# A change to a kernel

A Trainium2 kernel in raw Bass. Each change is traced through the code before it is run; then its result is given, and at the end why.

## The inputs

From the reference program:

~~~python
D_MODEL = 1024
BATCH = 1
SEQ = 256
DEPTH = 2
HEAD_DIM = 64
MIX_WIDTH = D_MODEL
GROUP_WIDTH = MIX_WIDTH // 2
N_HEADS = GROUP_WIDTH // HEAD_DIM
CONV_WIDTH = 31
MOBA_BLOCK = 256
MOBA_TOPK = 3
MOBA_Q_CHUNK = 32
NSA_KV_HEADS = 2
NSA_KV_WIDTH = NSA_KV_HEADS * HEAD_DIM
NSA_CMP_LEN = 32
NSA_CMP_STRIDE = 16
NSA_CMP_HIDDEN = 256
NSA_SEL_BLOCK = 64
NSA_TOPN = 16
NSA_WINDOW = 512
NSA_Q_CHUNK = 64
NSA_FORCE = 1e4
SWA_KV_HEADS = 2
SWA_KV_WIDTH = SWA_KV_HEADS * HEAD_DIM
SWA_WINDOW = 128
BAND_Q_BLOCK = 128
EPS = 1e-6
NEG = -1e30
TINY = 1e-30
EVEN_SIZES = (GROUP_WIDTH, GROUP_WIDTH, GROUP_WIDTH, GROUP_WIDTH, GROUP_WIDTH, GROUP_WIDTH, GROUP_WIDTH)
ODD_SIZES = (GROUP_WIDTH, NSA_KV_WIDTH, NSA_KV_WIDTH, NSA_KV_WIDTH, NSA_KV_WIDTH, NSA_KV_WIDTH,
             NSA_KV_WIDTH, 3 * N_HEADS, GROUP_WIDTH, GROUP_WIDTH, SWA_KV_WIDTH, SWA_KV_WIDTH, GROUP_WIDTH)
EVEN_IN = sum(EVEN_SIZES)
ODD_IN = sum(ODD_SIZES)
CHUNK = 64
MIX_WIDTH_2 = D_MODEL
D_FF = 2816
def setup_inputs(seed=0):
    out = dict(first_inputs(seed))
    for name, value in second_inputs(seed + 1).items():
        if name != "x":
            out[name + "_2"] = value
    return out
def setup_inputs(seed=0):
    import zlib
    import numpy as np
    out = dict(_drawn_inputs(seed))
    spreads = {}
    factors = {'norm_g': 2.797,
     'a_conv_b': 2.84,
     'a_ln_g': 5.279,
     'a_ln_b': 6.472,
     'b_qnorm_g': 8.0,
     'b_knorm_g': 8.0,
     'c_qnorm_g': 8.0,
     'c_knorm_cmp_g': 43.163,
     'c_knorm_slc_g': 8.0,
     'c_knorm_win_g': 8.0,
     'c_pos_k': 8.0,
     'c_pos_v': 43.056,
     'c_k_b1': 8.0,
     'c_k_b2': 35.782,
     'c_v_b1': 42.148,
     'c_v_b2': 25.993,
     'd_qnorm_g': 8.0,
     'd_knorm_g': 8.0,
     'd_sinks': 47.624,
     'a0_2': 20.44,
     'k_k_2': 200.0,
     'ln_x_b_2': 200.0,
     'ffn1_norm_2': 7.391,
     'mix_norm_2': 2.989,
     'w_lora_up_2': 8.0,
     'a_lora_up_2': 4.396,
     'k_a_2': 8.0,
     'r_k_2': 3.867,
     'ln_x_w_2': 45.834,
     'ffn2_norm_2': 7.537}
    for name, (base, spread) in spreads.items():
        noise = np.random.default_rng([zlib.crc32(name.encode()), seed]).standard_normal(out[name].shape)
        drawn = base * np.exp(spread * noise) if base else spread * noise
        out[name] = jnp.asarray(drawn.astype(out[name].dtype))
    for name, factor in factors.items():
        out[name] = (out[name] * factor).astype(out[name].dtype)
    return out
~~~

## The kernel

This version passes the check below. Parts that the changes do not touch are left out, as marked.

~~~python
from contextlib import ExitStack
import numpy as np
import concourse.bass as bass
from concourse import mybir
ALU = mybir.AluOpType
ACT = mybir.ActivationFunctionType
F32 = mybir.dt.float32
F32R = mybir.dt.float32r
AX_X = mybir.AxisListType.X
P = 128
T = 256
D = 1024
KT = D // P
NTT = T // P
DFF = 2816
FT = DFF // P
HD = 64
NH = 8
# ... lines 19 to 21 left out
CH = 64
# ... lines 23 to 25 left out
RING = 3 * SS
# ... lines 27 to 31 left out
INV_STEPS = 5
class Columns:
    def __init__(self):
        self.at, self.n = {}, 0
    def add(self, name, width):
        self.at[name] = (self.n, width)
        self.n += width
PAR = Columns()
for _name, _w in [("g%d" % i, KT) for i in range(8)] + [
        ("conv_w", 4 * CONV), ("conv_b", 4), ("a_ln_g", 4), ("a_ln_b", 4), ("b_q", 1), ("b_k", 1),
        ("c_q", 1), ("c_cmp", 1), ("c_slc", 1), ("c_win", 1), ("d_q", 1), ("d_k", 1),
        ("pos_k", 16), ("pos_v", 16), ("k_b1", 2), ("v_b1", 2), ("k_b2", 1), ("k_w2", 128), ("v_w2", 128)]:
    PAR.add(_name, _w)
for _l in range(2):
    for _name, _w in [("mu", 14), ("w0", 4), ("a0", 4), ("k_k", 4), ("k_a", 4), ("r_k", 4), ("ln_w", 4),
                      ("ln_b", 4)]:
# ... lines 48 to 55 stand in the diff
def constants():
    c = np.zeros((P, CST.n), np.float32)
    def put(name, a):
        o, w = CST.at[name]
        c[:, o:o + w] = np.asarray(a, np.float64).reshape(P, w)
    i, j = np.arange(P)[:, None], np.arange(P)[None, :]
    same = lambda s: (i // s) == (j // s)
    put("ident", i == j)
    put("ones", np.ones((P, P)))
    put("blk", same(HD))
    put("BD", same(HD))
    put("swap", (i // HD == j // HD) & ((i % HD + HD // 2) % HD == j % HD))
# ... lines 68 to 80 stand in the diff
    cos, sin = np.cos(ang).T, np.sin(ang).T
    cosf = np.concatenate([cos, cos, cos, cos], 0)
    sinf = np.concatenate([-sin, sin, -sin, sin], 0)
    put("cosq", cosf), put("sinq", sinf), put("cosk", cosf * 0.125), put("sink", sinf * 0.125)
    lg = np.log(1.0 - np.power(2.0, -5.0 - np.arange(4, dtype=np.float64)))
    dm = np.zeros((P, 2, 2, P))
    for e in range(2):
        for jj in range(2):
            dm[:, e, jj, :] = np.where(same(CH), np.exp(lg[2 * jj + e] * np.abs(i - j)), 0.0)
    put("DM", dm)
    tok = np.arange(T) % CH
# ... lines 92 to 135 left out
    return np.take(a, idx, axis=axis)
# ... lines 137 to 182 left out
def parameters(x):
    p = np.zeros((P, PAR.n), np.float32)
    def put(name, a):
        o, w = PAR.at[name]
        p[:, o:o + w] = a.reshape(P, w)
    col = lambda v: v.reshape(-1, P).T
# ... lines 189 to 223 left out
def split_plan(kind):
    last = {}
    for n, (first, tiles, _) in enumerate(jobs_of(kind)):
# ... lines 227 to 231 left out
SPLIT = {kind: split_plan(kind) for kind in ("even", "odd", "mix")}
# ... lines 233 to 261 left out
def build(nc, x_in, stream, params, csts, bias_in, lora_in, final_g, vb2, sinks, out):
    ctx = ExitStack()
    with ctx:
        def sb(name, *shape):
            return ctx.enter_context(nc.sbuf_tensor(name, [P, *shape], F32))
        def flat(ap):
            return ap.rearrange("p a b -> p (a b)")
        names = {}
        def sem(name):
            if name not in names:
                names[name] = ctx.enter_context(nc.semaphore(name))
            return names[name]
        PS = ctx.enter_context(nc.psum_tensor("PS", [P, 8, 512], F32))
# ... lines 275 to 287 left out
        def cst(name, lo=0, n=None):
            o, w = CST.at[name]
            return CSTt[:, o + lo:o + (w if n is None else lo + n)]
        ident = cst("ident")
# ... lines 292 to 299 left out
        PROJ_END = 2 * (RING * D + KT * T)
        SPLIT_END = PROJ_END + 2 * SS * T
        place = [0]
        def at(*shape):
            n = int(np.prod(shape))
            o = place[0]
            place[0] = o + n
            assert o + n <= ARENA, o + n
            a = arena[:, o:o + n]
            if len(shape) == 1:
                return a
            letters = "abcdef"[:len(shape)]
            return a.rearrange(f"p ({' '.join(letters)}) -> p {' '.join(letters)}",
                               **{c: s for c, s in zip(letters, shape)})
        HTt = arena[:, SPLIT_END:SPLIT_END + KT * T].rearrange("p (k t) -> p k t", k=KT)
        S = at(4, SPAN)
# ... lines 316 to 321 left out
        place[0] = PROJ_END
        ZA = at(4, T)
# ... lines 324 to 333 left out
        ZB = at(4, T)
# ... lines 335 to 346 left out
        shared_end = place[0]
# ... lines 348 to 350 left out
        place[0] = shared_end
        Q2 = at(4, T)
        KSW = at(2, T)
        KD = at(T)
        X2 = at(2, 2, T)
        R = at(2, 16, 2, NCMP)
        place[0] = 0
# ... lines 358 to 366 stand in the diff
        STm = at(2, 2, 2, P)
# ... lines 368 to 374 stand in the diff
        shifted = at(2, T)
        chunk_end = at(4, NCH)
        wg = at(2, T)
        twd = at(T)
        sgd = at(T)
        kS, rS, vS = at(4, T), at(4, T), at(4, T)
        sw = at(4, T)
        aS = at(4, T)
        gS = at(4, T)
        kkr = at(4, T)
        csum = at(4, T)
        em = at(4, T)
        en = at(4, T)
        ep = at(4, T)
        qR, kR = at(2, T), at(2, T)
        Vret = at(NTT, 512)
# ... lines 391 to 402 stand in the diff
        RpT = rS
        Yl = kh
        FG = arena[:, SPLIT_END + KT * T:SPLIT_END + KT * T + D]
        def bc(ap, n):
            return ap.unsqueeze(2).broadcast_to([ap.shape[0], ap.shape[1], n])
        def rep(ap, n):
# ... lines 409 to 414 stand in the diff
            def __init__(self, eng, name):
                self.eng, self.sem, self.n = eng, sem(name), 0
            def __call__(self, ins):
                ins.then_inc(self.sem, 1)
# ... lines 419 to 426 left out
        def _(sp):
# ... lines 428 to 464 left out
            sp.wait_ge(sem("out_stored"), 16 * NTT)
# ... lines 466 to 470 left out
        def _(pool):
# ... lines 472 to 475 left out
            pool.wait_ge(sem("x_loaded"), 16 * NTT)
            pool.wait_ge(sem(f"w_loaded{NS - 1}"), 16)
            pool.dma_start(CSTt[:, CST_HEAD:], csts[:, CST_HEAD:]).then_inc(sem("const_loaded"), 16)
            pool.dma_start(FULL_BIAS.rearrange("p a b -> p (a b)"), bias_in[:, 0:NH * SPAN]).then_inc(sem("const_loaded"), 16)
            pool.dma_start(SINK, sinks.broadcast_to([P, NH])).then_inc(sem("const_loaded"), 16)
            pool.dma_start(VB2, vb2.broadcast_to([P, HD])).then_inc(sem("const_loaded"), 16)
# ... lines 482 to 494 left out
            pool.dma_start(FG, final_g.broadcast_to([P, D])).then_inc(sem("gain_loaded"), 16)
        @block.tensor
        def _(pe):
# ... lines 498 to 562 left out
            def attention(kind, qs, ks, cmp_step):
                units = attention_units(kind)
                u0, p0, n = UNIT0[kind], PAIR0[kind], len(units)
                for s in range(n + 3):
                    if s < n:
                        qn, j, e, kn, v, m, h, gate, pair, first, last = units[s]
                        rows = slice(e * HD, (e + 1) * HD)
# ... lines 570 to 586 left out
                    if 0 <= s - 3 < n:
                        v_ = s - 3
                        qn, j, e, kn, vc, m, h, gate, pair, first, last = units[v_]
# ... lines 590 to 722 left out
            def ffn(tr0, f0, n):
                def gate_up(i):
                    s = i % SS
                    for part in range(2):
                        if i == 0:
                            pe.wait_ge(sem("gu_lo"), 2 * f0 + part + 1)
# ... lines 729 to 771 left out
            def mixer(l, tr0, jb0, n):
# ... lines 773 to 802 left out
                pe.matmul(PS[:, 1, :], cst("swap"), flat(qR[:]), start=True, stop=True).then_inc(sem("rot_made"), 1)
                pe.matmul(PS[:, 2, :], cst("swap"), flat(kR[:]), start=True, stop=True).then_inc(sem("rot_made"), 1)
                pe.wait_ge(sem("g_copied"), l + 1)
                pe.wait_ge(sem("tilde_made"), l + 1)
                for i, src in enumerate((em, csum, en, vS)):
                    b = 4 + 2 * (i % 2)
                    if i >= 2:
                        pe.wait_ge(sem("tok_copied"), 4 * l + i - 1)
                    for c2 in range(NTT):
                        for j in range(4):
                            ins = pe.transpose(PS[:, b + c2, j * P:(j + 1) * P],
# ... lines 814 to 827 stand in the diff
                                           kW[:, j, c2 * P:(c2 + 1) * P], ident)
                ins.then_inc(sem("kw_made"), 1)
                pe.wait_ge(sem("kw_copied"), l + 1)
                pe.wait_ge(sem("st_masked"), 2 * l + 2)
                for c in range(3):
                    c2, q = c // 2, c % 2
                    b = (2, 3, 0)[c]
                    rows = slice(q * CH, (q + 1) * CH)
# ... lines 836 to 843 left out
                for e in range(2):
                    rows = slice(e * HD, (e + 1) * HD)
# ... lines 846 to 862 left out
                for j in range(2):
                    ins = pe.matmul(PS[:, 4 + j, :], cst("blk"), flat(sw[:, 2 * j:2 * j + 2, :]), start=True, stop=True)
# ... lines 865 to 867 left out
                prods = ((csum, em), (em, csum), (en, em), (csum, ep), (en, ep))
                for g in range(2):
                    cc = slice(g * P, (g + 1) * P)
                    for i, (lhs, rhs) in enumerate(prods):
                        m = 5 * g + i
                        b = 4 + 2 * (m % 2)
                        if m == 1:
# ... lines 875 to 964 stand in the diff
                    for c in range(1, 4):
                        ins = pe.matmul(PS[:, 2 + j // 2, (j % 2) * T + c * CH:(j % 2) * T + (c + 1) * CH],
                                        Sst3[:, c - 1, j, :], RpT[:, j, c * CH:(c + 1) * CH], start=True, stop=True)
                ins.then_inc(sem("ys_made"), 1)
                pe.wait_ge(sem("y_sum_made"), l + 1)
                for j in range(2):
                    ins = pe.matmul(PS[:, 4 + j, :], cst("blk"), flat(Yl[:, 2 * j:2 * j + 2, :]), start=True, stop=True)
# ... lines 972 to 993 left out
        def _(act):
# ... lines 995 to 997 left out
            def rstd(n):
                act.preload_act_table_set("natural_log_exp_and_others")
                for t in range(NTT):
                    if n:
                        act.wait_ge(sem("x_made"), 4 * (n - 1) + 2 * t + 2)
                    elif t == 0:
                        act.wait_ge(sem("x_loaded"), 16 * NTT)
# ... lines 1005 to 1010 left out
            def hT_split(n):
                for i in range(4):
                    act.wait_ge(sem("hT_made"), 4 * n + i + 1)
                    half, cols = slice(4 * (i % 2), 4 * (i % 2) + 4), slice((i // 2) * P, (i // 2 + 1) * P)
                    act.activation(Hh[:, half, cols], HTt[:, half, cols], ACT.Copy).then_inc(sem("hT_hi"), 1)
            now = {}
            def split_to(count):
                tiles, last, _ = SPLIT[now["kind"]]
                for q in range(now["done"], count):
                    tile = 3 * now["tr0"] + tiles[q]
                    act.wait_ge(sem(f"w_loaded{tile // 3 % NS}"), 16 * (tile // 3 // NS + 1))
                    if q >= RING:
                        act.wait_ge(sem("job_made"), now["jb0"] + last[tiles[q - RING]] + 1)
                    act.activation(Wh[:, q % RING], Wr[:, tile % (3 * NS)], ACT.Copy).then_inc(sem("tile_hi"), 1)
# ... lines 1025 to 1040 left out
            def square_and_copy(jb0, hn0, n, i, dst, width=512):
                ps = job_made(jb0, n)
                act.activation(sq[:, i, 0:width], ps[:, 0:width], ACT.Square).then_inc(sem("sq_made"), 1)
                act.activation(dst, ps[:, 0:width], ACT.Copy).then_inc(sem("job_out"), 1)
            def inv_root(dst, src, scale, bias=None, out_scale=None):
                done.wait(done(act.activation(dst, src, ACT.Ln, scale=scale, bias=cst("eps") if bias is None else bias)))
# ... lines 1047 to 1074 left out
            def even_layer(jb0, hn0):
# ... lines 1076 to 1081 left out
                for n in range(4, 8):
                    dst = Q1 if n < 6 else K1
                    j = 2 * (n % 2)
                    square_and_copy(jb0, hn0, n, n - 4, flat(dst[:, j:j + 2, :]))
                for n in range(8, 10):
                    act.activation(V[:, n - 8, :], job_made(jb0, n), ACT.Copy).then_inc(sem("job_out"), 1)
                act.preload_act_table_set("natural_log_exp_and_others")
                headnorms("even", hn0, range(4))
                for n in range(10, 14):
                    dst = ZB if n < 12 else ZA
                    j = 2 * (n % 2)
                    act.activation(flat(dst[:, j:j + 2, :]), job_made(jb0, n), ACT.Silu).then_inc(sem("job_out"), 1)
# ... lines 1094 to 1104 left out
            def odd_layer(jb0, hn0):
# ... lines 1106 to 1128 left out
                for n in range(6, 10):
                    dst = Q1 if n < 8 else Q2
# ... lines 1131 to 1136 left out
                for n in range(10, 14):
                    dst = ZA if n < 12 else ZB
                    j = 2 * (n % 2)
                    act.activation(flat(dst[:, j:j + 2, :]), job_made(jb0, n), ACT.Silu).then_inc(sem("job_out"), 1)
# ... lines 1141 to 1144 left out
                def hook(s):
                    if s == 2:
                        act.wait_ge(sem("pct_made"), 1)
                        act.activation(flat(PcT), PS[:, 2, :], ACT.Copy).then_inc(sem("pct_copied"), 1)
# ... lines 1149 to 1169 left out
            def ffn(tr0, f0):
# ... lines 1171 to 1173 left out
                def step(i, it=None):
# ... lines 1175 to 1178 left out
                    act.activation(Ah[:, s, :], aT[:, s, :], ACT.Copy).then_inc(sem("act_hi"), 1)
# ... lines 1180 to 1191 left out
            def mixer(l, jb0):
                act.wait_ge(sem("const_loaded"), CONSTS)
                def raw_copy(n):
# ... lines 1195 to 1197 left out
                    act.activation(raw[:, n % 2, :, 1:T + 1], ps, ACT.Copy).then_inc(sem("job_out"), 1)
# ... lines 1199 to 1218 left out
                act.activation(flat(gS), banks(4), ACT.Copy).then_inc(sem("g_copied"), 1)
                act.wait_ge(sem("kkr_made"), l + 1)
                act.activation(flat(kksq), flat(kkr), ACT.Square).then_inc(sem("kksq_made"), 1)
# ... lines 1222 to 1228 left out
                act.activation(flat(en), flat(csum), ACT.Exp, scale=KAPPA).then_inc(sem("decay_exp"), 1)
                act.wait_ge(sem("kkss_bounded"), l + 1)
                done.wait(done(act.activation(flat(sw), flat(sw), ACT.Ln, scale=KK_SCALE)))
                act.activation(flat(sw), flat(sw), ACT.Exp, scale=-0.5, bias=cst("kkb")).then_inc(sem("kkrs_made"), 1)
                for n, dst in ((7, qR), (8, kR)):
                    act.activation(flat(dst), job_made(jb0, n), ACT.Copy).then_inc(sem("job_out"), 1)
                for n in (9, 10):
                    act.activation(Vret[:, n - 9, :], job_made(jb0, n), ACT.Copy).then_inc(sem("job_out"), 1)
# ... lines 1237 to 1240 left out
                for i, dst in enumerate((None, Btok, Ktok, Vtok)):
                    act.wait_ge(sem("tok_made"), 4 * l + i + 1)
                    b = 4 + 2 * (i % 2)
                    for c2 in range(NTT):
# ... lines 1245 to 1247 left out
                        else:
                            ins = act.activation(dst[:, c2, :], PS[:, b + c2, :], ACT.Copy)
                    ins.then_inc(sem("tok_copied"), 1)
                act.wait_ge(sem("kw_made"), l + 1)
                act.activation(flat(Kwtok), PS[:, 1, :], ACT.Copy).then_inc(sem("kw_copied"), 1)
                act.preload_act_table_set("natural_log_exp_and_others")
                for e in range(2):
                    act.wait_ge(sem("oret_made"), 2 * l + e + 1)
                    act.activation(flat(Osq[:, 2 * e:2 * e + 2, :]), PS[:, e, :], ACT.Square)
                    ins = act.activation(flat(Oret[:, 2 * e:2 * e + 2, :]), PS[:, e, :], ACT.Copy)
                ins.then_inc(sem("osq_made"), 1)
                act.wait_ge(sem("oss_made"), l + 1)
# ... lines 1260 to 1280 stand in the diff
                inv_root(flat(aS), banks(6), 1.0 / HD, cst("lneps")).then_inc(sem("gn_rs_made"), 1)
            for n, (kind, l, tr0, jb0, f0, hn0) in enumerate(PHASES):
                rstd(n)
                if kind.startswith("ffn"):
# ... lines 1285 to 1298 left out
        def _(dve):
# ... lines 1300 to 1302 left out
            def normed(n, gain):
# ... lines 1304 to 1307 left out
                def part(i):
                    return slice(4 * (i % 2), 4 * (i % 2) + 4), slice((i // 2) * P, (i // 2 + 1) * P)
                def gained(i):
                    half, cols = part(i)
# ... lines 1312 to 1314 left out
                def low(i):
                    half, cols = part(i)
# ... lines 1317 to 1326 left out
            def split_to(count):
                tiles, last, _ = SPLIT[now["kind"]]
# ... lines 1329 to 1343 left out
            def add_to_x(n, factor):
                for t in range(NTT):
                    for half in range(2):
                        dve.wait_ge(sem("acc_made"), 4 * n + 2 * t + half + 1)
                        cols = slice(half * 512, (half + 1) * 512)
                        dve.scalar_tensor_tensor(X[:, t, cols], PS[:, 2 * t + half, :], factor, X[:, t, cols],
                                                 ALU.mult, ALU.add).then_inc(sem("x_made"), 1)
# ... lines 1351 to 1358 left out
            def attention(kind, z_of, hook):
                units = attention_units(kind)
                u0, p0, n = UNIT0[kind], PAIR0[kind], len(units)
                for s in range(n + 5):
                    if s < n:
# ... lines 1364 to 1370 left out
                        dve.scalar_tensor_tensor(S[:, r, :], PS[:, 4 + s % 2, 0:SPAN], HD ** -0.5,
                                                 (FULL_BIAS, WIN_BIAS)[m][:, h, :],
                                                 ALU.mult, ALU.add).then_inc(sem("s_biased"), 1)
# ... lines 1374 to 1381 left out
                    if 0 <= s - 1 < n:
# ... lines 1383 to 1386 left out
                        if m:
                            done.wait(done(dve.tensor_tensor(den[:, r, :], den[:, r, :], sexp[:, r, :], ALU.add)))
# ... lines 1389 to 1404 left out
            def even_layer(jb0, hn0):
# ... lines 1406 to 1410 left out
                for c in range(4):
                    dve.tensor_scalar(conv[:, c, :], hpad[:, c, 0:T], par("conv_w", c, 1), par("conv_b", c, 1),
                                      ALU.mult, ALU.add).then_inc(sem("conv_step"), 1)
# ... lines 1414 to 1441 left out
            def odd_layer(jb0, hn0):
# ... lines 1443 to 1463 left out
                for j in range(4):
                    rows = slice(32 * j, 32 * j + 32)
# ... lines 1466 to 1492 left out
                mask = cst("cmp_mask").rearrange("p (t n) -> p t n", t=2)
# ... lines 1494 to 1508 left out
            def split_gu(tr0, f0, i, it=None, parts=(0, 1)):
                for part in parts:
                    dve.wait_ge(sem("gu_hi"), turns(it, 2 * FLOOP, 2 * (f0 + i) + part + 1))
# ... lines 1512 to 1543 left out
            def mixer(l, jb0):
# ... lines 1545 to 1569 left out
                dve.tensor_tensor(flat(em), flat(csum), flat(sw), ALU.subtract).then_inc(sem("csum_made"), 1)
# ... lines 1571 to 1577 left out
                dve.tensor_scalar(flat(sw), banks(6), 1e-24, None, ALU.max).then_inc(sem("kkss_bounded"), 1)
# ... lines 1579 to 1582 left out
                done.wait(done(dve.scalar_tensor_tensor(flat(kh), flat(kh), 1.0, flat(kS), ALU.add, ALU.mult)))
                split_for(8)
                dve.wait_ge(sem("kkrs_made"), l + 1)
                done.wait(done(dve.tensor_tensor(flat(kkr), flat(kkr), flat(sw), ALU.mult)))
# ... lines 1587 to 1592 left out
                done.wait(done(dve.tensor_tensor(flat(csum), flat(kkr), flat(aS), ALU.mult)))
# ... lines 1594 to 1597 left out
                done.wait(done(dve.tensor_copy(chunk_end, ep.rearrange("p j (c t) -> p j c t", c=NCH)[:, :, :, CH - 1])))
                dve.tensor_tensor(flat(ep), flat(ep), flat(rS), ALU.mult).then_inc(sem("tilde_made"), 1)
                for n in range(10, 13):
                    split_for(n)
                for i, (a, c_, s_) in enumerate(((qR, "cosq", "sinq"), (kR, "cosk", "sink"))):
# ... lines 1603 to 1607 left out
                    done.wait(done(dve.tensor_tensor(a, a, tR, ALU.add)))
                dve.tensor_tensor(flat(qW), flat(qR), cst("QW"), ALU.mult)
                dve.tensor_tensor(flat(kW), flat(kR), cst("KW"), ALU.mult).then_inc(sem("ret_qk_made"), 1)
                dm = cst("DM").rearrange("p (e j n) -> p e j n", e=2, j=2)
                for e in range(2):
                    dve.wait_ge(sem("st_made"), 2 * l + e + 1)
# ... lines 1614 to 1635 left out
                dve.wait_ge(sem("tok_made"), 4 * l + 4)
                dve.tensor_tensor(flat(vS), banks(4), flat(vS), ALU.mult).then_inc(sem("bonus_made"), 1)
                dsts = (("XI", "M2"), (Lab, "SL"), (LakT, "SU"), (LrbT, "IU"), (LrkT, "IU"))
                for g in range(2):
# ... lines 1640 to 1660 stand in the diff
                dve.wait_ge(sem("state_sum"), 3 * l + 1)
                dve.tensor_tensor(Sst3[:, 0], PS[:, 6, :].rearrange("p (j n) -> p j n", j=4), EM, ALU.mult)\
                   .then_inc(sem("state_made"), 1)
                dve.wait_ge(sem("m_made"), 2 * l + 2)
                mt = Mt.rearrange("p c j n -> p (c j) n")
                done.wait(done(dve.tensor_tensor(mt, bank2(0, P), rep(cst("BD"), 8), ALU.mult)))
                dve.tensor_tensor(mt, mt, rep(ident, 8), ALU.add).then_inc(sem("m_masked"), 1)
                dve.wait_ge(sem("state_made"), 3 * l + 1)
                done.wait(done(dve.tensor_tensor(EM, rep(cst("BD"), 4), bc(chunk_end[:, :, 1], P), ALU.mult)))
# ... lines 1670 to 1680 stand in the diff
                        done.wait(done(dve.tensor_tensor(EM, rep(cst("BD"), 4), bc(chunk_end[:, :, 2], P), ALU.mult)))
                dve.wait_ge(sem("yl_copied"), 2 * l + 2)
                dve.wait_ge(sem("ys_made"), l + 1)
                for jj in range(2):
                    ys = PS[:, 2 + jj, :].rearrange("p (j t) -> p j t", j=2)[:, :, CH:T]
                    yl = Yl[:, 2 * jj:2 * jj + 2, CH:T]
                    ins = dve.tensor_tensor(yl, yl, ys, ALU.add)
                ins.then_inc(sem("y_sum_made"), 1)
                dve.wait_ge(sem("gn_sum"), 2 * l + 1)
                dve.scalar_tensor_tensor(flat(Yl), banks(4), -1.0 / HD, flat(Yl), ALU.mult, ALU.add)\
                   .then_inc(sem("y_centred"), 1)
                dve.wait_ge(sem("gn_rs_made"), l + 1)
                done.wait(done(dve.tensor_tensor(flat(Yl), flat(Yl), flat(aS), ALU.mult)))
# ... lines 1694 to 1697 left out
                done.wait(done(dve.tensor_tensor(flat(Yl), flat(Yl), flat(vS), ALU.add)))
                dve.tensor_tensor(flat(YT[:, 0:4, :]), flat(Yl), flat(gS), ALU.mult).then_inc(sem("y_mix_made"), 1)
# ... lines 1700 to 1730 left out
~~~

## The check

Each version is built for the chip and then run in the instruction-level simulator with its race detector on. The run must end, and the outputs must be finite and agree with the reference within bounds. A version can fail by a data race, a semaphore race, a deadlock, NaN or inf, wrong values, a read of memory that it has not written, or a refusal by the build. The simulator fills memory that was never written with NaN and refuses most reads of bytes that still belong to an earlier tile.

## Change 1, to the kernel above

~~~diff
--- before.py
+++ after.py
@@ -48,8 +48,8 @@
         PAR.add(f"{_name}{_l}", _w)
 CST = Columns()
 for _name, _w in [("ident", P), ("ones", P), ("blk", P), ("swap", P), ("eps", 1), ("lneps", 1), ("kkb", 1),
-                  ("SU", P), ("IU", P), ("SL", P), ("M2", P)] + [(f"M{4 << i}", P) for i in range(INV_STEPS)] + [
-        ("BD", P), ("cosq", T), ("sinq", T), ("cosk", T), ("sink", T), ("DM", 4 * P), ("QW", 2 * T), ("KW", 2 * T),
+                  ("SU", CH), ("IU", CH), ("SL", CH), ("M2", CH)] + [(f"M{4 << i}", CH // 2) for i in range(INV_STEPS)] + [
+        ("I64", CH), ("BD", P), ("cosq", T), ("sinq", T), ("cosk", T), ("sink", T), ("DM", 4 * P), ("QW", 2 * T), ("KW", 2 * T),
         ("g64", 2), ("scan", T), ("cmp_bias", 16 * NCMP), ("cmp_mask", 2 * NCMP)]:
     CST.add(_name, _w)
 CST_HEAD = CST.at["SU"][0]
@@ -68,13 +68,16 @@
     put("eps", np.full((P, 1), EPS))
     put("lneps", np.full((P, 1), LNX_EPS))
     put("kkb", np.full((P, 1), 0.5 * np.log(KK_SCALE)))
-    put("SU", same(CH) & (j > i))
-    put("IU", same(CH) & (j >= i))
-    put("SL", same(CH) & (j < i))
-    put("M2", same(2) & (j > i))
+    row, col = i % CH, np.arange(CH)[None, :]
+    put("SU", col > row)
+    put("IU", col >= row)
+    put("SL", col < row)
+    put("M2", (row // 2 == col // 2) & (col > row))
+    put("I64", row == col)
     for k in range(INV_STEPS):
         s = 2 << k
-        put(f"M{2 * s}", same(2 * s) & ~same(s) & (j > i))
+        n = np.arange(CH // 2)[None, :]
+        put(f"M{2 * s}", (row // (2 * s) == n // s) & (row % (2 * s) < s))
     half = HD // 2
     inv = (1.0 / np.power(np.float32(10000.0), np.linspace(0.0, 1.0, half, dtype=np.float32))).astype(np.float32)
     ang = (np.arange(T, dtype=np.float32)[:, None] * inv[None, :]).astype(np.float32)
@@ -358,9 +361,9 @@
         AW = at(NTT, NH, 2, HD)
         Btok, Ktok, Vtok = at(NTT, 512), at(NTT, 512), at(NTT, 512)
         matrices = place[0]
-        Lab, LakT, LrbT, LrkT = ([at(NH, P) for _ in range(2)] for _ in range(4))
+        Lab, LakT, LrbT, LrkT = (at(2, NH, CH) for _ in range(4))
         assert place[0] <= PROJ_END
-        place[0] = matrices
+        place[0] = matrices + 4 * 2 * NH * CH
         qW, kW = at(2, T), at(2, T)
         tR = at(2, T)
         Kwtok = at(NTT, 256)
@@ -368,7 +371,7 @@
         RS = at(3, 2, P)
         Oret = at(4, T)
         ret_rs = at(4 * T)
-        assert place[0] <= matrices + 8 * NH * P
+        assert place[0] <= PROJ_END
         place[0] = PROJ_END
         kh = at(4, T)
         raw = at(2, 2, T + 1)
@@ -391,12 +394,17 @@
         gret = at(4, T)
         kksq = YT[:, 0:4, :]
         Osq = YT[:, 4:8, :]
-        as_matrices = lambda a: a.rearrange("p a b -> p (a b)").rearrange("p (m n) -> p m n", n=P)
-        XI = [as_matrices(kkr), as_matrices(kS)]
-        YI = [as_matrices(em), as_matrices(csum)]
-        GI = [as_matrices(en), as_matrices(aS)]
-        AU = [flat(a).rearrange("p (a n) -> p a n", a=2) for a in YI]
-        Mt = GI[0].rearrange("p (c j) n -> p c j n", c=2)
+        XI = flat(kkr).rearrange("p (g m n) -> p g m n", g=2, n=CH)
+        YI = flat(kS).rearrange("p (g s n) -> p g s n", g=2, n=P)
+        GI = flat(aS)[:, 0:2 * NH * CH // 2].rearrange("p (g m n) -> p g m n", g=2, n=CH // 2)
+        def place_of(j, e):
+            return 4 * e + j
+        def half(q):
+            return slice(q * CH, (q + 1) * CH)
+        def later_columns(a, s):
+            return a.rearrange("p m (b two i) -> p m b two i", two=2, i=s)[:, :, :, 1, :]
+        AU = [flat(a).rearrange("p (a n) -> p a n", a=2) for a in (em, csum)]
+        Mt = flat(en).rearrange("p (c j n) -> p c j n", c=2, n=P)
         aw = AW.rearrange("p a b c d -> p (a b c d)")
         Sst3 = aw[:, 0:3 * 4 * P].rearrange("p (c j n) -> p c j n", c=3, j=4)
         EM = aw[:, 3 * 4 * P:4 * 4 * P].rearrange("p (j n) -> p j n", j=4)
@@ -409,6 +417,8 @@
             return ap.unsqueeze(1).broadcast_to([ap.shape[0], n, ap.shape[1]])
         def banks(a, n=2):
             return PS[:, a:a + n, :].rearrange("p a b -> p (a b)")
+        def chunks_of(a, g):
+            return banks(a).rearrange("p (q m t) -> p m q t", q=2, t=CH)[:, 4 * g:4 * g + 4]
         def bank2(a, w):
             return banks(a).rearrange("p (a b) -> p a b", b=w)
         class Steps:
@@ -814,14 +824,15 @@
                                                src[:, j, c2 * P:(c2 + 1) * P], ident)
                     ins.then_inc(sem("tok_made"), 1)
                 pe.wait_ge(sem("ret_qk_made"), l + 1)
-                for e in range(2):
-                    rows = slice(e * HD, (e + 1) * HD)
-                    for j in range(2):
-                        for c2 in range(NTT):
-                            cc = slice(c2 * P, (c2 + 1) * P)
+                for j in range(2):
+                    for c2 in range(NTT):
+                        cc = slice(c2 * P, (c2 + 1) * P)
+                        for e in range(2):
+                            rows = slice(e * HD, (e + 1) * HD)
                             ins = pe.matmul(PS[:, 3 * (1 - e), (2 * j + c2) * P:(2 * j + c2 + 1) * P],
                                             kR[rows, j, cc], qR[rows, j, cc], start=True, stop=True)
-                    ins.then_inc(sem("st_made"), 1)
+                            if j == 1 and c2 == NTT - 1:
+                                ins.then_inc(sem("st_made"), 1)
                 for c2 in range(NTT):
                     for j in range(2):
                         ins = pe.transpose(PS[:, 1, (2 * c2 + j) * P:(2 * c2 + j + 1) * P],
@@ -875,90 +886,114 @@
                             pe.wait_ge(sem("tok_copied"), 4 * l + 4)
                         if m >= 2:
                             pe.wait_ge(sem("l_masked"), 10 * l + m - 1)
-                        for e in range(2):
-                            rows = slice(e * HD, (e + 1) * HD)
-                            for j in range(4):
-                                ins = pe.matmul(PS[:, b + e, j * P:(j + 1) * P], lhs[rows, j, cc], rhs[rows, j, cc],
-                                                start=True, stop=True)
+                        for j in range(4):
+                            o = j * CH
+                            for q in range(2):
+                                tokens = slice(g * P + q * CH, g * P + (q + 1) * CH)
+                                for e in range(2):
+                                    rows = slice(e * HD, (e + 1) * HD)
+                                    ins = pe.matmul(PS[half(q), b + e, o:o + CH], lhs[rows, j, tokens],
+                                                    rhs[rows, j, tokens], start=True, stop=True)
                         ins.then_inc(sem("l_made"), 1)
                 for g in range(2):
-                    for e in range(2):
-                        for j in range(4):
+                    pe.wait_ge(sem("l_masked"), 10 * l + 5 * g + 3)
+                    for j in range(4):
+                        for e in range(2):
                             h = 2 * j + e
-                            if g == 0 and e == 0 and j == 0:
-                                pe.wait_ge(sem("l_masked"), 10 * l + 10)
-                            ins = pe.matmul(PS[:, g, h * HD:(h + 1) * HD], LakT[g][:, 4 * e + j, :],
-                                            Vtok[:, g, h * HD:(h + 1) * HD], start=True, stop=True)
+                            for q in range(2):
+                                ins = pe.matmul(PS[half(q), 2 * g + q, h * HD:(h + 1) * HD],
+                                                LakT[half(q), g, place_of(j, e), :],
+                                                Vtok[half(q), g, h * HD:(h + 1) * HD], start=True, stop=True)
                     ins.then_inc(sem("w1_made"), 1)
                 pe.wait_ge(sem("w1_copied"), 2 * l + 2)
+                pe.wait_ge(sem("l_masked"), 10 * l + 10)
                 for s in range(INV_STEPS):
                     for g in range(2):
                         pe.wait_ge(sem("xi_made"), 2 * l * (INV_STEPS + 1) + 2 * s + g + 1)
-                        for m in range(8):
-                            ins = pe.matmul(PS[:, 4 + 2 * g + m // 4, (m % 4) * P:(m % 4 + 1) * P],
-                                            Lab[g][:, m, :], XI[g][:, m, :], start=True, stop=True)
+                        later = later_columns(XI[:, g], 2 << s)
+                        for j in range(4):
+                            for e in range(2):
+                                o = (2 * e + j // 2) * P
+                                for q in range(2):
+                                    ins = pe.matmul(PS[half(j % 2), 4 + 2 * g + q, o:o + CH // 2],
+                                                    Lab[half(q), g, place_of(j, e), :],
+                                                    later[half(q), place_of(j, e)], start=True, stop=True)
                         ins.then_inc(sem("gi_made"), 1)
-                        for m in range(8):
-                            ins = pe.transpose(PS[:, 2 * g + m // 4, (m % 4) * P:(m % 4 + 1) * P],
-                                               XI[g][:, m, :], ident)
+                        pairs = XI[:, g].rearrange("p (s a) n -> p s (a n)", a=2)
+                        for m in range(4):
+                            ins = pe.transpose(PS[:, g, m * P:(m + 1) * P], pairs[:, m], ident)
                         ins.then_inc(sem("yi_made"), 1)
                     for g in range(2):
                         st = 2 * (INV_STEPS * l + s) + g
                         pe.wait_ge(sem("gi_masked"), st + 1)
                         pe.wait_ge(sem("yi_copied"), st + 1)
-                        for m in range(8):
-                            ins = pe.matmul(PS[:, 4 + 2 * g + m // 4, (m % 4) * P:(m % 4 + 1) * P],
-                                            YI[g][:, m, :], GI[g][:, m, :], start=True, stop=True)
+                        for m in range(4):
+                            for q in range(2):
+                                for a in range(2):
+                                    ins = pe.matmul(PS[half(q), 4 + 2 * g + a, m * P:m * P + CH // 2],
+                                                    YI[half(a), g, m, q * CH:(q + 1) * CH],
+                                                    GI[half(a), g, 4 * q + m, :], start=True, stop=True)
                         ins.then_inc(sem("xg_made"), 1)
                 for g in range(2):
                     pe.wait_ge(sem("xi_made"), 2 * l * (INV_STEPS + 1) + 2 * INV_STEPS + g + 1)
                     for h in range(NH):
-                        m = 4 * (h % 2) + h // 2
-                        ins = pe.matmul(PS[:, 4 + 2 * g + h // 4, (h % 4) * P:(h % 4 + 1) * P], XI[g][:, m, :],
-                                        AW[:, g, h].rearrange("p a b -> p (a b)"), start=True, stop=True)
+                        for q in range(2):
+                            ins = pe.matmul(PS[half(q), 4 * g + 2 * q + h // 4, (h % 4) * P:(h % 4 + 1) * P],
+                                            XI[half(q), g, place_of(h // 2, h % 2), :],
+                                            AW[half(q), g, h].rearrange("p a b -> p (a b)"), start=True, stop=True)
                     ins.then_inc(sem("au_made"), 1)
-                pe.wait_ge(sem("au_copied"), 2 * l + 2)
-                for c in (1, 2):
-                    g, q = c // 2, c % 2
-                    rows = slice(q * CH, (q + 1) * CH)
-                    for j in range(4):
-                        ins = pe.matmul(PS[:, c - 1, j * P:(j + 1) * P], AU[g][rows, 0, j * P:(j + 1) * P],
-                                        Btok[rows, g, j * P:(j + 1) * P], start=True, stop=True)
-                    ins.then_inc(sem("m_made"), 1)
+                pe.wait_ge(sem("au_copied"), 4 * l + 4)
+                for j in range(4):
+                    for c in (1, 2):
+                        g, q = c // 2, c % 2
+                        ins = pe.matmul(PS[:, c - 1, j * P:(j + 1) * P], AU[g][half(q), 0, j * P:(j + 1) * P],
+                                        Btok[half(q), g, j * P:(j + 1) * P], start=True, stop=True)
+                        if j == 3:
+                            ins.then_inc(sem("m_made"), 1)
                 def own(c, b, last):
                     g, q = c // 2, c % 2
-                    rows = slice(q * CH, (q + 1) * CH)
                     for j in range(4):
                         o = PS[:, b, j * P:(j + 1) * P]
-                        pe.matmul(o, Btok[rows, g, j * P:(j + 1) * P], AU[g][rows, 1, j * P:(j + 1) * P],
-                                  start=True, stop=False)
-                        ins = pe.matmul(o, Ktok[rows, g, j * P:(j + 1) * P], Vtok[rows, g, j * P:(j + 1) * P],
-                                        start=False, stop=last)
-                        if not last:
-                            ins = pe.matmul(o, Mt[:, c - 1, j, :], Sst3[:, c - 1, j, :], start=False, stop=True)
+                        pe.matmul(o, Btok[half(q), g, j * P:(j + 1) * P], AU[g][half(q), 1, j * P:(j + 1) * P],
+                                  start=(j == 0), stop=False, skip_group_check=True)
+                        ins = pe.matmul(o, Ktok[half(q), g, j * P:(j + 1) * P], Vtok[half(q), g, j * P:(j + 1) * P],
+                                        start=False, stop=last, skip_group_check=True)
+                    return ins
+                def carried(c, b):
+                    for j in range(4):
+                        ins = pe.matmul(PS[:, b, j * P:(j + 1) * P], Mt[:, c - 1, j, :], Sst3[:, c - 1, j, :],
+                                        start=False, stop=True, skip_group_check=True)
                     return ins
                 own(0, 6, True).then_inc(sem("state_sum"), 1)
+                own(1, 7, False)
                 for g in range(2):
                     for j in range(4):
-                        for e in range(2):
-                            m, h = 4 * e + j, 2 * j + e
-                            ins = pe.matmul(PS[e * HD:(e + 1) * HD, 2 + g, j * P:(j + 1) * P], AU[g][:, 0, h * HD:(h + 1) * HD],
-                                            LrbT[g][:, m, :], start=True, stop=True)
+                        for q in range(2):
+                            for e in range(2):
+                                h, o = 2 * j + e, (4 * g + j) * CH
+                                ins = pe.matmul(PS[half(e), 2 + q, o:o + CH], AU[g][half(q), 0, h * HD:(h + 1) * HD],
+                                                LrbT[half(q), g, place_of(j, e), :], start=True, stop=True)
                     ins.then_inc(sem("rp_made"), 1)
                 pe.wait_ge(sem("m_masked"), l + 1)
                 pe.wait_ge(sem("state_made"), 3 * l + 1)
-                own(1, 7, False).then_inc(sem("state_sum"), 1)
+                carried(1, 7).then_inc(sem("state_sum"), 1)
+                own(2, 0, False)
                 for g in range(2):
                     for j in range(4):
-                        for e in range(2):
-                            m, h = 4 * e + j, 2 * j + e
-                            o = PS[e * HD:(e + 1) * HD, 4 + g, j * P:(j + 1) * P]
-                            pe.matmul(o, AU[g][:, 1, h * HD:(h + 1) * HD], LrbT[g][:, m, :], start=True, stop=False)
-                            ins = pe.matmul(o, Vtok[:, g, h * HD:(h + 1) * HD], LrkT[g][:, m, :],
-                                            start=False, stop=True)
-                    ins.then_inc(sem("yl_made"), 1)
-                pe.wait_ge(sem("state_made"), 3 * l + 2)
-                own(2, 6, False).then_inc(sem("state_sum"), 1)
+                        for part in range(2):
+                            for q in range(2):
+                                for e in range(2):
+                                    h, o = 2 * j + e, (4 * g + j) * CH
+                                    lhs = AU[g][half(q), 1] if part == 0 else Vtok[half(q), g]
+                                    ins = pe.matmul(PS[half(e), 4 + q, o:o + CH], lhs[:, h * HD:(h + 1) * HD],
+                                                    (LrbT, LrkT)[part][half(q), g, place_of(j, e), :],
+                                                    start=(part == 0), stop=(part == 1))
+                    if g == 0:
+                        ins.then_inc(sem("yl_made"), 1)
+                        pe.wait_ge(sem("state_made"), 3 * l + 2)
+                        carried(2, 0).then_inc(sem("state_sum"), 1)
+                    else:
+                        ins.then_inc(sem("yl_made"), 1)
                 pe.wait_ge(sem("rp_added"), 2 * l + 2)
                 pe.wait_ge(sem("state_made"), 3 * l + 3)
                 for j in range(4):
@@ -1260,21 +1295,23 @@
                 inv_root(ret_rs, banks(2), 1.0 / P).then_inc(sem("ret_rs_made"), 1)
                 for g in range(2):
                     act.wait_ge(sem("w1_made"), 2 * l + g + 1)
-                    act.activation(AW[:, g, :, 1, :], PS[:, g, :].rearrange("p (h n) -> p h n", n=HD), ACT.Copy)\
-                       .then_inc(sem("w1_copied"), 1)
+                    for q in range(2):
+                        ins = act.activation(AW[half(q), g, :, 1, :],
+                                             PS[half(q), 2 * g + q, :].rearrange("p (h n) -> p h n", n=HD), ACT.Copy)
+                    ins.then_inc(sem("w1_copied"), 1)
                 for s in range(INV_STEPS):
                     for g in range(2):
                         act.wait_ge(sem("yi_made"), 2 * (INV_STEPS * l + s) + g + 1)
-                        act.activation(flat(YI[g]), banks(2 * g), ACT.Copy).then_inc(sem("yi_copied"), 1)
+                        act.activation(flat(YI[:, g]), PS[:, g, :], ACT.Copy).then_inc(sem("yi_copied"), 1)
                 for g in range(2):
                     act.wait_ge(sem("au_made"), 2 * l + g + 1)
-                    act.activation(AU[g].rearrange("p a (h n) -> p a h n", n=HD),
-                                   banks(4 + 2 * g).rearrange("p (h a n) -> p a h n", a=2, n=HD), ACT.Copy)\
+                    act.activation(AU[g][half(0)].rearrange("p a (h n) -> p a h n", n=HD),
+                                   banks(4 * g)[half(0)].rearrange("p (h a n) -> p a h n", a=2, n=HD), ACT.Copy)\
                        .then_inc(sem("au_copied"), 1)
                 for g in range(2):
                     act.wait_ge(sem("yl_made"), 2 * l + g + 1)
-                    act.activation(Yl[:, :, g * P:(g + 1) * P], PS[:, 4 + g, :].rearrange("p (j t) -> p j t", j=4),
-                                   ACT.Copy).then_inc(sem("yl_copied"), 1)
+                    tokens = Yl[:, :, g * P:(g + 1) * P].rearrange("p j (q t) -> p j q t", q=2)
+                    act.activation(tokens, chunks_of(4, g), ACT.Copy).then_inc(sem("yl_copied"), 1)
                 act.wait_ge(sem("y_centred"), l + 1)
                 act.activation(flat(sw), flat(Yl), ACT.Square).then_inc(sem("ysq_made"), 1)
                 act.wait_ge(sem("gn_sum"), 2 * l + 2)
@@ -1640,21 +1677,29 @@
                     for i, (dst, mask) in enumerate(dsts):
                         m = 5 * g + i
                         dve.wait_ge(sem("l_made"), 10 * l + m + 1)
-                        d = XI[g] if dst == "XI" else dst[g]
-                        dve.tensor_tensor(d, bank2(4 + 2 * (m % 2), P), rep(cst(mask), 8), ALU.mult)\
+                        d = (XI if dst == "XI" else dst)[:, g].rearrange("p (e j) n -> p e j n", e=2)
+                        b = 4 + 2 * (m % 2)
+                        dve.tensor_tensor(d, PS[:, b:b + 2, 0:4 * CH].rearrange("p e (j n) -> p e j n", j=4),
+                                          rep(cst(mask), 4).unsqueeze(1).broadcast_to([P, 2, 4, CH]), ALU.mult)\
                            .then_inc(sem("l_masked"), 1)
                 for g in range(2):
                     dve.wait_ge(sem("l_masked"), 10 * l + 5 * g + 1)
-                    dve.tensor_tensor(XI[g], XI[g], rep(ident, 8), ALU.add).then_inc(sem("xi_made"), 1)
+                    dve.tensor_tensor(XI[:, g], XI[:, g], rep(cst("I64"), NH), ALU.add).then_inc(sem("xi_made"), 1)
                 for s in range(INV_STEPS):
                     for g in range(2):
                         dve.wait_ge(sem("gi_made"), 2 * (INV_STEPS * l + s) + g + 1)
-                        dve.tensor_tensor(GI[g], bank2(4 + 2 * g, P), rep(cst(f"M{4 << s}"), 8), ALU.mult)\
-                           .then_inc(sem("gi_masked"), 1)
+                        dve.tensor_tensor(GI[:, g], bank2(4 + 2 * g, P)[:, :, 0:CH // 2], rep(cst(f"M{4 << s}"), NH),
+                                          ALU.mult).then_inc(sem("gi_masked"), 1)
                     for g in range(2):
                         dve.wait_ge(sem("xg_made"), 2 * (INV_STEPS * l + s) + g + 1)
-                        dve.tensor_tensor(flat(XI[g]), flat(XI[g]), banks(4 + 2 * g), ALU.add)\
-                           .then_inc(sem("xi_made"), 1)
+                        later = later_columns(XI[:, g], 2 << s).rearrange("p (s a) b i -> p s a b i", a=2)
+                        more = banks(4 + 2 * g).rearrange("p (a s n) -> p s a n", a=2, n=P)[:, :, :, 0:CH // 2]                            .rearrange("p s a (b i) -> p s a b i", i=2 << s)
+                        dve.tensor_tensor(later, later, more, ALU.add).then_inc(sem("xi_made"), 1)
+                for g in range(2):
+                    dve.wait_ge(sem("au_made"), 2 * l + g + 1)
+                    dve.tensor_copy(AU[g][half(1)].rearrange("p a (h n) -> p a h n", n=HD),
+                                    banks(4 * g + 2)[half(1)].rearrange("p (h a n) -> p a h n", a=2, n=HD))\
+                       .then_inc(sem("au_copied"), 1)
                 dve.wait_ge(sem("au_made"), 2 * l + 2)
                 em_at = done(dve.tensor_tensor(EM, rep(cst("BD"), 4), bc(chunk_end[:, :, 0], P), ALU.mult))
                 done.wait(em_at)
@@ -1670,11 +1715,12 @@
                 for g in range(2):
                     dve.wait_ge(sem("rp_made"), 2 * l + g + 1)
                     cc = slice(g * P, (g + 1) * P)
-                    dve.tensor_tensor(RpT[:, :, cc], PS[:, 2 + g, :].rearrange("p (j t) -> p j t", j=4),
-                                      ep[:, :, cc], ALU.add).then_inc(sem("rp_added"), 1)
+                    dve.tensor_tensor(RpT[:, :, cc].rearrange("p j (q t) -> p j q t", q=2), chunks_of(2, g),
+                                      ep[:, :, cc].rearrange("p j (q t) -> p j q t", q=2), ALU.add)\
+                       .then_inc(sem("rp_added"), 1)
                 for c in (1, 2):
                     dve.wait_ge(sem("state_sum"), 3 * l + c + 1)
-                    dve.tensor_tensor(Sst3[:, c], PS[:, 8 - c if c == 1 else 6, :].rearrange("p (j n) -> p j n", j=4),
+                    dve.tensor_tensor(Sst3[:, c], PS[:, 7 if c == 1 else 0, :].rearrange("p (j n) -> p j n", j=4),
                                       EM, ALU.mult).then_inc(sem("state_made"), 1)
                     if c == 1:
                         dve.wait_ge(sem("state_made"), 3 * l + 2)
~~~

### Trace

1. Hunks in order.
- Constants: SU, IU, SL, M2 shrink to 64 columns, the M4.. masks to 32, and I64 is added.
- Arena: Lab, LakT, LrbT, LrkT become `at(2, NH, CH)`. qW through ret_rs move behind them.
- Overlays: XI on kkr, YI on kS, GI on aS, AU on em and csum, Mt on en. New helpers are `half`, `place_of`, `later_columns` and `chunks_of`.
- PE: the st_made loop is interleaved. The l products and w1 (banks 0..3) become per chunk, as do gi, xg and au (banks 0..7), and yi transposes two places at a time. The m, own, carried, rp (banks 2, 3) and yl (banks 4, 5) products are also rewritten.
- ACT: w1, yi, AU half 0 and Yl copies change.
- DVE: masks, XI updates, AU half 1, RpT and state reads change.

2. Space. AW takes 2048 words and Btok, Ktok, Vtok take 3072, so `matrices` = 5120. The four matrices take 4096. Then come qW, kW, tR, Kwtok 2048, STm 1024, RS 768, Oret 1024 and ret_rs 1024. The end is 15104. PROJ_END is 2·(1024·RING + 2048) with RING a multiple of 3. The old assert needed 13312, so RING is at least 6 and PROJ_END at least 16384. It fits.

3. Masks. For k=0, s=2, `M4` keeps row//4 == n//2 and row%4 < 2, where n counts only later columns. `later_columns(XI[:, g], 2 << s)` picks index two=1 with i=2, so n = 2b+i, which agrees. At k=4, s=32, b has one value and n is 0..31. The mask is read as `M{4 << s}`, the same name. The dropped columns held zeros in the masked product.

4. L products. Lane group e writes bank b+e, chunk q writes partitions half(q), and j takes columns 64j. DVE reads `PS[:, b:b + 2, 0:4 * CH]`, all of it written. The order (e j) equals `place_of`. Each bank sees one row tile, so the rule against different row tiles in one bank at once, in the Trainium skill's PSUM page, is kept.

5. Inversion. gi for (j, e, q) lands in bank 4+2g+q, block 2e+j//2, half j%2. GI index 4q+s with s = place//2 is therefore right. The yi transposes give partitions (a n) and columns (q i). xg contracts half(a) of both operands into bank 4+2g+a, half(q). DVE's `(a s n) -> s a n` matches XI's (s a). YI's later writer ACT follows yi_made, which follows DVE's xi_made. `later` and `more` carry four free dims as written. In `more`, b and i are contiguous and fold to three; `later` folds further. Whether the builder folds them is not printed.

6. Does w1 for g=1, now in banks 2 and 3, meet ACT's `inv_root(ret_rs, banks(2), ...)`? Directly before it PE waits for l_masked 10l+8. In the old layout ret_rs sat at 4864..5888 past `matrices`, over LrbT[0] at 4096..5120. For that passing version to be free of a race, DVE must have been ordered after ACT's ret_rs write before its i=3 mask at g=0. That mask is increment 10l+4, below 10l+8. The ordering carries over as an inference, since lines 1614 to 1635 are left out.

7. au. q=0 uses banks 4g and 4g+1 on half 0; q=1 uses 4g+2 and 4g+3 on half 1. ACT reads `banks(4 * g)[half(0)]` and DVE reads `banks(4 * g + 2)[half(1)]`, both fully written. There are four increments per layer on au_copied, two per engine, and PE waits for 4l+4, which needs all four.

8. State sums. `start=(j == 0)` clears bank 7 once. Later j blocks find clear bits and overwrite, then accumulate. `carried(1, 7)` adds after state_made 3l+1. own(2, 0) reuses bank 0 after m_masked, when DVE has read it. DVE reads bank 0 at c=2. The has_written rule is respected. In yl, the starts of one j precede its part 1 accumulations in all four bank and half regions, so no partial sum is lost.

9. rp. Old code gave each g its own bank: `PS[e * HD:(e + 1) * HD, 2 + g, ...]`. New code writes `PS[half(e), 2 + q, o:o + CH]` with o = (4g+j)·64. So g=0 fills columns 0..255 of banks 2 and 3, and g=1 fills columns 256..511 of the same banks. After g=0, `ins.then_inc(sem("rp_made"), 1)` gives 2l+1, and PE goes straight into g=1 with no wait.

10. Does DVE hold back until g=1 is finished? It runs `dve.wait_ge(sem("rp_made"), 2 * l + g + 1)`, so for l=0, g=0 it passes at 1. It then reads `chunks_of(2, g)`, banks 2 and 3, all 128 partitions. The last of its earlier waits on PE are state_sum 3l+1, incremented before rp, and m_made 2l+2, also before rp; it waits for its own state_made too. None implies rp_made 2l+2. PE's next wait, m_masked, stands after both rp groups. The read for g=0 and the PE writes for g=1 are unordered, in the same bank and the same quadrants. The columns are disjoint, but the Trainium skill's PSUM page says engines collide by bank × quadrant, whatever the address.

11. Is an actual overlap plausible? After state_sum, PE issues own(1, 7), 8 matmuls, then 16 for each g. DVE meanwhile does the state product, two 1024-column passes over Mt and EM. Both are work of a few microseconds, so DVE may well arrive during g=1.

12. yl repeats the pattern. g=0 writes columns 0..255 of banks 4 and 5 and increments yl_made. PE waits for state_made 3l+2, runs carried(2, 0), then writes g=1 into the same banks. ACT reads `chunks_of(4, g)` for g=0 on yl_made 2l+1. PE does not wait for yl_copied before g=1, and DVE's state_made does not depend on it. This pair is unordered too.

13. Remaining order. st_made now increments for e=0 just before the last e=1 matmul, but those are banks 3 and 0. m_made is read only at 2l+2. No cycle of waits appears: DVE's AU copy needs au_made, which needs only earlier xi_made.

14. Weighing. The arithmetic, coverage and overlays hold on the printed lines. The fault met first is rp: a DVE read of banks 2 and 3 beside PE writes into them, with yl after it. The remaining doubt is whether the detector compares banks or only bytes. The forecast is a PSUM bank conflict.

Verdict before the run: it fails with a data race (chance of passing: 32 in 100).

### Result

The version failed with a data race.

~~~text
PsumBankConflict: PSUM bank conflict (core 0): DVE READ(PS) and the earlier PE WRITE(PS) both use PSUM bank 2, partitions 0-31, and nothing orders them: the earlier instruction is PE instruction #4420 and engine DVE is only synchronized with PE instructions through #4407.
Prior Instruction I-4042 :  PE Matmult out=[dt.float32@PS_set+1472:[[4096, 64], [1, 64]]] in=[dt.float32@arena_set+7872:[[34400, 64], [1, 64]], dt.float32@arena_set+27540:[[34400, 64], [1, 64]]] start_tensor_calc=True stop_tensor_calc=True tile_size=(64, 64) tile_position=(0, 0) 
Current Instruction I-10054 : DVE TensorTensor wait:S[rp_made]>=1 out=[dt.float32@arena_set+21012:[[34400, 128], [256, 4], [1, 128]]] in=[dt.float32@PS_set+1024:[[4096, 128], [64, 4], [512, 2], [1, 64]], dt.float32@arena_set+30228:[[34400, 128], [256, 4], [1, 128]]] op=AluOpType.add  update:S[rp_added]++1
~~~

## Trying a fix

Steps 9 and 10 found it: DVE's g=0 read at 1024, released by rp_made>=1 and synchronized through PE #4407, meets #4420, the g=1 write at 1472 in bank 2. Waiting for both groups orders it without moving banks; step 12's yl copy needs the same cure.

~~~diff
--- before.py
+++ after.py
@@ -1310,5 +1310,5 @@
                        .then_inc(sem("au_copied"), 1)
                 for g in range(2):
-                    act.wait_ge(sem("yl_made"), 2 * l + g + 1)
+                    act.wait_ge(sem("yl_made"), 2 * l + 2)
                     tokens = Yl[:, :, g * P:(g + 1) * P].rearrange("p j (q t) -> p j q t", q=2)
                     act.activation(tokens, chunks_of(4, g), ACT.Copy).then_inc(sem("yl_copied"), 1)
@@ -1714,5 +1714,5 @@
                 done.wait(done(dve.tensor_tensor(EM, rep(cst("BD"), 4), bc(chunk_end[:, :, 1], P), ALU.mult)))
                 for g in range(2):
-                    dve.wait_ge(sem("rp_made"), 2 * l + g + 1)
+                    dve.wait_ge(sem("rp_made"), 2 * l + 2)
                     cc = slice(g * P, (g + 1) * P)
                     dve.tensor_tensor(RpT[:, :, cc].rearrange("p j (q t) -> p j q t", q=2), chunks_of(2, g),
~~~

Both readers now start after the last PE write to their two banks, and the later writers already wait for rp_added and, through y_sum_made, yl_copied. No cycle appears: PE finishes rp without rp_added, and its yl g=1 needs only state_made 3l+2, which DVE supplies without yl_copied. The increments still total two per layer. A conflict or wrong value in the later state sums, hidden so far by the first stop, is the remaining risk, and looks small. Chance of passing: 88 in 100.

The patched version passed the check.

The pass confirms that the two waits leave no conflict the check reports; it did not test the `yl_made` line alone, and the patched version was not run on a chip. The patch cures the fault. It gives up the overlap of each g=0 read with PE's g=1 products. Ahead of the wait for `state_made` 3l+2, PE also waits for `m_masked` and `state_made` 3l+1, and DVE gives both before its `RpT` adds.

## Why change 1 failed

The deciding rule is that two engines must be ordered per PSUM bank and quadrant, even where their columns are disjoint. It stands in the Trainium skill's page on PSUM and in the message's wording. Before the change each group filled its own bank, `2 + g` for `rp` and `4 + g` for `yl`, so a reader could take group 0 while PE filled the other bank. A chip would raise a collision and may return wrong data if the accesses overlap; whether they do depends on timing, not run.

The trace in hindsight. The forecast was right. Steps 9 and 10 decided it.

Step 11 is false in "two 1024-column passes over Mt and EM": the two 1024-column passes are both over `mt`, and `EM` has 4·128 = 512 columns. Its "may well arrive during g=1" is a guess that the result does not settle; the check needs only the missing order.

Step 6 rested on left-out lines, as it said. Step 12's second fault is not named by the message, but the repair removes it, so the patched version lacks it. The result settles step 14's doubt about banks or bytes: the detector compares banks. The pass also settles step 5's doubt about folding.

To carry over. When a PSUM layout change makes groups that had separate banks share them, recheck each reader that waits for only its own group. Each such read and every PE write to the same bank and quadrant must be ordered, even where the columns are disjoint: either the reader waits for the write, or PE waits for the read before it writes.
